# A change to a kernel

A Trainium2 kernel in raw Bass. Each change is traced through the code before it is run; then its result is given, and at the end why.

## The inputs

From the reference program:

~~~python
D_MODEL = 1024
BATCH = 1
SEQ = 1024
DEPTH = 2
N_META = 16
GRID_W = 64
N_MIXERS = 3
RMS_EPS = 1e-6
NA_HEADS = 16
NA_HEAD_DIM = D_MODEL // NA_HEADS
WIN_H = 8
WIN_W = 16
COL_QBLOCK = WIN_W
COL_KBLOCK = 2 * WIN_W
GQA_Q_HEADS = 16
GQA_KV_HEADS = 4
GQA_HEAD_DIM = D_MODEL // GQA_Q_HEADS
Q_BLOCK = 128
ROPE_THETA = 10000.0
ML_HEADS = 4
ML_QK_DIM = D_MODEL // (2 * ML_HEADS)
ML_V_DIM = D_MODEL // ML_HEADS
ML_CHUNK = 64
FFN_RAW = -(-8 * D_MODEL // 3)
FFN_HIDDEN = -(-FFN_RAW // 256) * 256
kernel_name = 'hybrid_natten_gqa_mlstm_encoder'
_drawn_inputs = setup_inputs
def setup_inputs(seed: int = 0) -> dict:
    key = jax.random.key(seed)
    ks = jax.random.split(key, 24)
    f32 = jnp.float32
    n_a = len(range(0, DEPTH, N_MIXERS))
    n_b = len(range(1, DEPTH, N_MIXERS))
    n_c = len(range(2, DEPTH, N_MIXERS))
    def w(k, shape, fan_in):
        return jax.random.normal(k, shape, f32) * (fan_in ** -0.5)
    def gain(k, shape):
        return 1.0 + 0.05 * jax.random.normal(k, shape, f32)
    gqa_cols = (GQA_Q_HEADS + 2 * GQA_KV_HEADS) * GQA_HEAD_DIM
    ml_cols = 2 * ML_HEADS * ML_QK_DIM + 2 * ML_HEADS * ML_V_DIM + 4 * ML_HEADS
    ib = 0.1 * jax.random.normal(ks[15], (n_c, 2, ML_HEADS), f32)
    fb = jnp.linspace(3.0, 6.0, ML_HEADS, dtype=f32) + 0.1 * jax.random.normal(ks[16], (n_c, 2, ML_HEADS), f32)
    c_gate_bias = jnp.stack([ib[:, 0], fb[:, 0], ib[:, 1], fb[:, 1]], axis=1)
    return {
        'x': jax.random.normal(ks[0], (BATCH, SEQ, D_MODEL), f32),
        'meta_tokens': jax.random.normal(ks[1], (N_META, D_MODEL), f32),
        'norm_mix': gain(ks[2], (DEPTH, D_MODEL)),
        'norm_ffn': gain(ks[3], (DEPTH, D_MODEL)),
        'norm_final': gain(ks[4], (D_MODEL,)),
        'a_w_qkv': w(ks[5], (n_a, D_MODEL, 3 * D_MODEL), D_MODEL),
        'a_rel_bias': 0.5 * jax.random.normal(ks[6], (n_a, NA_HEADS, 2 * WIN_H - 1, 2 * WIN_W - 1), f32),
        'a_meta_bias': 0.1 * jax.random.normal(ks[7], (n_a, NA_HEADS, N_META), f32),
        'a_w_o': w(ks[8], (n_a, D_MODEL, D_MODEL), D_MODEL),
        'b_w_qkv': w(ks[9], (n_b, D_MODEL, gqa_cols), D_MODEL),
        'b_q_norm': gain(ks[10], (n_b, GQA_HEAD_DIM)),
        'b_k_norm': gain(ks[11], (n_b, GQA_HEAD_DIM)),
        'b_w_o': w(ks[12], (n_b, D_MODEL, D_MODEL), D_MODEL),
        'c_w_in': w(ks[13], (n_c, D_MODEL, ml_cols), D_MODEL),
        'c_gate_bias': c_gate_bias,
        'c_out_norm': gain(ks[14], (n_c, ML_HEADS * ML_V_DIM)),
        'c_w_o': w(ks[17], (n_c, ML_HEADS * ML_V_DIM, D_MODEL), ML_HEADS * ML_V_DIM),
        'ffn_w1': w(ks[18], (DEPTH, D_MODEL, FFN_HIDDEN), D_MODEL),
        'ffn_w3': w(ks[19], (DEPTH, D_MODEL, FFN_HIDDEN), D_MODEL),
        'ffn_w2': w(ks[20], (DEPTH, FFN_HIDDEN, D_MODEL), FFN_HIDDEN),
    }
def setup_inputs(seed=0):
    import zlib
    import numpy as np
    out = dict(_drawn_inputs(seed))
    spreads = {}
    factors = {'norm_mix': 3.271, 'a_meta_bias': 8.0, 'b_q_norm': 8.0, 'b_k_norm': 8.0}
    for name, (base, spread) in spreads.items():
        noise = np.random.default_rng([zlib.crc32(name.encode()), seed]).standard_normal(out[name].shape)
        drawn = base * np.exp(spread * noise) if base else spread * noise
        out[name] = __import__('jax').numpy.asarray(drawn.astype(out[name].dtype))
    for name, factor in factors.items():
        out[name] = (out[name] * factor).astype(out[name].dtype)
    return out
~~~

## The kernel

This version passes the check below. Parts that the changes do not touch are left out, as marked.

~~~python
from contextlib import ExitStack
import numpy as np
import concourse.bass as bass
from concourse import mybir
from concourse.alu_op_type import AluOpType as ALU
F32 = mybir.dt.float32
F32R = mybir.dt.float32r
BF16 = mybir.dt.bfloat16
ACT = mybir.ActivationFunctionType
AX = mybir.AxisListType
P = 128
D = 1024
KC = D // P
GRID = 1024
# ... lines 15 to 17 left out
CW = 348
TP = NB * CW
BANKS = [(NB, CW), (2, 512)]
TOK = [TP, GRID]
# ... lines 22 to 24 left out
CB = 16
NJ = COLS // CB
WIN_R, WIN_C = 8, 16
WC = 32
K0 = [0, 8, 24, 32]
E0 = [16, 8, 8, 0]
WR = 12
SN = (WR + 1) * WC
KN = (ROWS + 2) * COLS
HD = 64
NH = 16
NPAIR = NH // 2
TILES = 18
VF = 5
FILL_AT = [3, 3, 2] * 3
O_FILL = [14, 15, 16, 17, 19, 20, 22]
PV_AT = [2, 5, 7, 8]
X_BANK = [6, 4]
OUTS = 4
F_BANK = [(6, 7), (5, 2), (0, 1), (3, 4)]
HID = 2816
FIT = HID // (2 * P)
# ... lines 47 to 50 left out
QB = 512
NBP = GH * GRID // (2 * QB)
KT = 9
STEPS = NBP * KT
# ... lines 55 to 59 left out
NT = [QB, QB, TP - GRID]
# ... lines 61 to 69 left out
LAG = 2
# ... lines 71 to 76 stand in the diff
    es = ExitStack()
    with es:
        def sem(name):
            return es.enter_context(nc.semaphore(name))
        def sb(name, shape, dt, stack=None):
            return (stack or es).enter_context(nc.sbuf_tensor(name, shape, dt))
        oh_spill = nc.dram_tensor("oh_spill", (P, KC, TP), F32, kind="Internal").ap()
        ol_spill = nc.dram_tensor("ol_spill", (P, KC, TP), F32, kind="Internal").ap()
        h_spill = nc.dram_tensor("h_spill", (P, KC, TP), F32, kind="Internal").ap()
        o_spill = nc.dram_tensor("o_spill", (P, KC, TP), F32, kind="Internal").ap()
        bias_rows = nc.dram_tensor("bias_rows", (NH, CB, ARR, EW), F32, kind="Internal").ap()
        PS = es.enter_context(nc.psum_tensor("PS", [P, 8, 512], F32))
        D0, D1 = 0, 3
        OB = (5, 3)
        wraw = sb("wraw", [P, 2, 512], F32)
        wh = sb("wh", [P, 2, 512], F32R)
        wl = sb("wl", [P, 2, 512], F32R)
        rstd = sb("rstd", [P, TP], F32)
        ssq = sb("ssq", [P, TP], F32)
        ident = sb("ident", [P, P], F32)
# ... lines 97 to 103 stand in the diff
        sst = sb("sst", [P, 9], F32)
        with ExitStack() as st:
# ... lines 106 to 115 left out
        uh = sb("uh", [P, KC, TP], F32R)
        ul = sb("ul", [P, KC, TP], F32R)
        with ExitStack() as st_h:
            h = sb("h", [P, KC, TP], F32, st_h)
# ... lines 120 to 135 stand in the diff
                ol = sb("ol", [P, KC, TP], F32R, st)
            with ExitStack() as st:
                yh = sb("yh", [P, KC, TP], F32R, st)
                yl = sb("yl", [P, KC, TP], F32R, st)
                at0 = sb("at0", [P, 2, TP], F32, st)
# ... lines 141 to 148 stand in the diff
            q2 = sb("q2", [P, 2, TW], F32, st)
# ... lines 150 to 190 left out
        def taken(i):
            return 4 * (i // 3) + i % 3 + 1 + (i % 3 == 2)
# ... lines 193 to 203 left out
        s_wrd = sem("weight_ready")
        s_un = sem("unit_multiplied")
        s_df = sem("group_read")
# ... lines 207 to 212 left out
        s_ssq = sem("squares_summed")
# ... lines 214 to 225 left out
        s_silu = sem("silu_made")
        s_gh = sem("g_hi_made")
        s_gr = sem("g_ready")
        s_hsp = sem("h_spilled")
# ... lines 230 to 240 left out
        def tile_tokens(i):
            return bass.ds(2 * P * (i // 2) + i % 2, P, step=2)
# ... lines 243 to 249 stand in the diff
        w_kv = w_qkv_b[:, :, NH * HD:].rearrange("p k (s c) -> p k s c", s=2)
        w_o = [kview(A["a_w_o"][0]), kview(A["b_w_o"][0])]
        w_1 = [kview(A["ffn_w1"][l]) for l in range(2)]
        w_3 = [kview(A["ffn_w3"][l]) for l in range(2)]
        w_2 = [kview(A["ffn_w2"][l]) for l in range(2)]
# ... lines 255 to 270 left out
        s_th = sem("t_copied")
# ... lines 272 to 314 left out
        s_sr = sem("silu_scaled")
        s_grcp = sem("gqa_sums_inverted")
# ... lines 317 to 322 stand in the diff
            def fetch(n, slot, src):
                if not (isinstance(n, int) and n < 2):
                    sp.wait_ge(s_wrd, n - 1)
                if len(src.shape) == 4:
                    dst = wraw[:, slot, :].rearrange("p (k s c) -> p k s c", s=2, c=HD)
                    sp.dma_start(dst[:, :, 0, :], src[:, :, 0, :]).then_inc(s_rawk[slot], 16)
                    sp.dma_start(dst[:, :, 1, :], src[:, :, 1, :]).then_inc(s_raw[slot], 16)
# ... lines 330 to 332 left out
            def fetch_chunk(n, w, c0):
                for j in range(2):
                    fetch(n + j, j, w[:, 4 * j:4 * j + 4, bass.ds(c0, P)])
# ... lines 336 to 342 left out
            def fetch_ffn(l):
                fetch_up(U_FF[l], l, 0)
                with sp.Fori(0, FIT - 1) as i:
# ... lines 346 to 351 stand in the diff
            def load_bias(p):
                if p < 2:
                    sp.wait_ge(s_brow, 16 * CB)
                else:
                    sp.wait_ge(s_bm, 34 * (p - 1))
# ... lines 357 to 416 left out
            for m in range(2):
                fetch_chunk(U_WO[1] + 2 * m, w_o[1], P * m)
            for g in range(NG):
# ... lines 420 to 426 stand in the diff
                sp.dma_start(out_g[:, CB * (i // 2):CB * (i // 2) + CB, :]
                             .rearrange("r (c z) d -> z r c d", z=2)[i % 2],
                             fin[:, i % OUTS, :]).then_inc(s_out[i % OUTS], 16)
            for stored in s_out:
                sp.wait_ge(stored, 16 * 8 // OUTS)
        @block.gpsimd
        def _(po):
# ... lines 434 to 442 left out
            def split_pair(n, half, w=512, kv=None):
                if kv is not None:
                    for k_loaded in s_rawk:
                        po.wait_ge(k_loaded, 16 * (kv + 1))
                split(n, 0, half + 1, w)
                split(n + 1, 1, half + 1, w)
            def split_ffn(l):
                n0 = U_FF[l]
                with po.Fori(0, 4) as i:
                    split_pair(2 * i + n0, i + n0 // 2)
                with po.Fori(0, FIT - 1) as i:
                    for q in range(4):
                        split_pair(16 * i + (n0 + 8 + 2 * q), 8 * i + (n0 // 2 + 4 + q))
                    for q in range(4):
# ... lines 457 to 462 stand in the diff
            def split_unit(n):
                split(n, n % 2, n // 2 + 1)
            nc.gpsimd.memset(vt[:, :, :], 0.0).then_inc(s_zero, 1)
            po.wait_ge(s_pad, 3)
            for n in range(4):
                split_unit(n)
            po.wait_ge(s_hsp, 16 * KC)
# ... lines 470 to 576 left out
            for g in range(NG):
                for s in range(STEPS):
# ... lines 579 to 582 left out
                    if n == 0 and kt == KT - 1:
                        split_pair(U_WO[1], U_WO[1] // 2)
                    if s in L_AT and g + 1 < NG:
                        po.wait_ge(s_pacc, PADD * n + min(kt, PADD))
# ... lines 587 to 593 stand in the diff
                nb, cw = BANKS[l]
                pe.wait_ge(s_wrd, n + 1)
                for i, k in enumerate(ks_):
                    w0 = P * (k % 4)
# ... lines 598 to 606 left out
                if done:
                    mm.then_inc(s_un, 1)
            def dense(n, set_, xh, xl, need, l=0):
                pe.wait_ge(s_df, need)
                for j in range(2):
                    unit(n + j, j, set_, xh, xl, range(4 * j, 4 * j + 4), j == 0, j == 1, l)
# ... lines 613 to 628 stand in the diff
                    mm = nc.tensor.matmul(PS[:, set_ + c, 0:cw], w, x[:, c * cw:(c + 1) * cw],
                                          start=True, stop=True)
                return mm
            def spread_first():
                pe.wait_ge(s_rs, 1)
                for i in range(9):
                    n = P if i < 8 else TP - GRID
                    mm = nc.tensor.matmul(PS[:, D1 + i // 4, P * (i % 4):P * (i % 4) + n],
                                          ssv[:, i:i + 1].to_broadcast([P, P]), ident[:, 0:n],
                                          start=True, stop=True)
                mm.then_inc(s_st, 1)
            def stat(k):
# ... lines 641 to 646 stand in the diff
                def up(n, g, first=0):
                    for b in range(2):
                        for q, set_ in ((0, D0), (1, D1)):
                            if first and not b and not q:
                                dense_of_new_u(n, 2 * l + 1, g - 2, l)
                                continue
# ... lines 653 to 659 stand in the diff
                up(ub, gb, 1)
                with pe.Fori(0, FIT // 2) as i:
# ... lines 662 to 1002 left out
            for s in range(NG * STEPS - LAG, NG * STEPS):
# ... lines 1004 to 1012 stand in the diff
            mm.then_inc(s_st, 1)
# ... lines 1014 to 1026 left out
        def _(act):
            def squares(k, m, buf, sem_, need):
                act.wait_ge(sem_, need)
                if m >= 2:
                    act.wait_ge(s_acc, (KC - 1) * (k - 1) + m - 1)
                t = TOK[k // 3]
                nc.scalar.activation(buf[:, m % 2, 0:t], h[:, m, 0:t], ACT.Square).then_inc(s_sq, 1)
                if k == 4:
                    nc.scalar.activation(hg[:, m, :], h[:, m, 0:GRID], ACT.Copy,
                                         scale=gains[:, 4, m:m + 1]).then_inc(s_hg, 1)
                if k < 4:
                    if k == 2 and m >= 6:
                        act.wait_ge(s_un, U_FF[0] + 168 + KC)
                    nc.scalar.activation(u_hi[k][:, m, 0:t], h[:, m, 0:t], ACT.Copy,
                                         scale=gains[:, k, m:m + 1]).then_inc(s_uh, 1)
            def root(k):
                act.wait_ge(s_df, G_ST[k] + 1)
                t = TOK[k // 3]
                nc.scalar.activation(ssq[:, 0:t], rstd[:, 0:t], ACT.Sqrt).then_inc(s_rt, 1)
            def ffn(l):
                gb = G_FF[l]
                def up(g, par):
                    for b in range(2):
# ... lines 1050 to 1066 stand in the diff
                    for m in range(OR):
                        act.dma_start(oraw[:, m, 0:GRID], o_spill[:, m, 0:GRID]).then_inc(s_old[m], 16)
                for m in range(KC):
                    act.dma_start(h[:, m, :], h_spill[:, m, :]).then_inc(s_hld, 16)
                for m in range(KC if l else 0):
                    act.wait_ge(s_old[m % OR], 16 * (m // OR + 1))
                    nc.scalar.activation(oh[:, m, 0:TOK[l]], oraw[:, m % OR, 0:TOK[l]], ACT.Copy).then_inc(s_oh, 1)
# ... lines 1074 to 1283 left out
            for s in range(NG * STEPS):
# ... lines 1285 to 1299 left out
                if g + 1 < NG:
                    if at_ in H_AT:
                        hi_part(g + 1, (g + 1) % 2, H_AT.index(at_))
# ... lines 1303 to 1309 stand in the diff
            act.wait_ge(s_rs, 5)
            for i in range(8):
# ... lines 1312 to 1314 left out
                nc.scalar.activation(fin[:, i % OUTS, 0:512], PS[:, F_BANK[i % 4][0], :], ACT.Copy,
                                     scale=ssv[:, i:i + 1]).then_inc(s_fca, 1)
        @block.vector
        def _(dve):
            def add_square(k, m, buf):
                t = TOK[k // 3]
                dve.wait_ge(s_sq, KC * (k - 1) + m + 1)
                if m == 0:
                    ins = nc.vector.tensor_copy(ssq[:, 0:t], buf[:, 0, 0:t])
                else:
                    dve.wait_ge(s_acc, (KC - 1) * (k - 1) + m)
                    ins = nc.vector.tensor_tensor(ssq[:, 0:t], ssq[:, 0:t], buf[:, m % 2, 0:t], ALU.add)
                ins.then_inc(s_ssq if m == KC - 1 else s_acc, 1)
                if k < 4:
                    dve.wait_ge(s_uh, KC * k + m + 1)
                    nc.vector.scalar_tensor_tensor(u_lo[k][:, m, 0:t], h[:, m, 0:t], gains[:, k, m:m + 1],
                                                   u_hi[k][:, m, 0:t].bitcast(F32), op0=ALU.mult,
                                                   op1=ALU.subtract).then_inc(s_ur, 1)
# ... lines 1333 to 1342 left out
            def rsqrt(k, buf):
                dve.wait_ge(s_st, k + 1)
                l = k // 3
                nb, cw = BANKS[l]
                nc.vector.tensor_scalar(banks(rstd[:, 0:TOK[l]], l), PS[:, D1:D1 + nb, 0:cw], 1.0 / D, EPS,
                                        ALU.mult, ALU.add).then_inc(s_df, 1)
                if k == 2:
                    dve.wait_ge(s_df, G_GQ)
                    for j in range(3):
                        rows = slice(32 * j, 32 * j + 32)
                        nc.vector.tensor_scalar(epsx[rows, 0:NT[j]], rstd[rows, QB * j:QB * j + NT[j]], EPS, None,
                                                ALU.mult).then_inc(s_vx, 1)
                dve.wait_ge(s_rt, k + 1)
                refine(rstd[:, 0:TOK[l]], ssq[:, 0:TOK[l]], buf[:, 0, 0:TOK[l]], k).then_inc(s_rs, 1)
                dve.wait_ge(s_rs, k + 1)
# ... lines 1358 to 1362 left out
            def ffn(l):
                ub, gb = U_FF[l], G_FF[l]
                (nb, cw), tok = BANKS[l], slice(0, TOK[l])
                def up(n, g, k, par):
                    for b in range(2):
                        a3 = banks(at[l][:, b, tok], l)
                        dve.wait_ge(s_un, n + (4 * b + 2))
                        dve.wait_ge(s_gr, k + b)
                        nc.vector.tensor_tensor(a3, PS[:, D0:D0 + nb, 0:cw], banks(rstd[:, tok], l),
                                                ALU.mult).then_inc(s_df, 1)
                        dve.wait_ge(s_silu, k + (b + 1))
                        nc.vector.tensor_tensor(at[l][:, b, tok], at[l][:, b, tok], rstd[:, tok], ALU.mult).then_inc(s_sr, 1)
                        dve.wait_ge(s_sr, k + (b + 1))
# ... lines 1376 to 1382 stand in the diff
                        if m == 0:
                            dve.wait_ge(s_df, g)
                        add_to_h(m, D1 if m % 2 else D0, s_un, n + (m + 1), l)
# ... lines 1386 to 1392 left out
                dve.wait_ge(s_df, gb + 124)
                for m in range(KC):
                    add_to_h(m, D1 if m % 2 else D0, s_un, ub + 168 + m + 1, l)
# ... lines 1396 to 1403 stand in the diff
                    tok = slice(0, TOK[l])
                    nc.vector.tensor_tensor(ol[:, m, tok], oraw[:, m % OR, tok], oh[:, m, tok].bitcast(F32),
                                            ALU.subtract).then_inc(s_or, 1)
# ... lines 1407 to 1714 left out
            sum_rest(NBP * NG - 1)
# ... lines 1716 to 1722 stand in the diff
            refine(ssv[:, 0:8], ssy[:, 0:8], sst[:, 0:8], 4).then_inc(s_rs, 1)
# ... lines 1724 to 1786 left out
~~~

## The check

Each version is built for the chip and then run in the instruction-level simulator with its race detector on. The run must end, and the outputs must be finite and agree with the reference within bounds. A version can fail by a data race, a semaphore race, a deadlock, NaN or inf, wrong values, a read of memory that it has not written, or a refusal by the build. The simulator fills memory that was never written with NaN and refuses most reads of bytes that still belong to an earlier tile.

## Change 1, to the kernel above

~~~diff
--- before.py
+++ after.py
@@ -71,6 +71,14 @@
 PADD = 5
 DADD = 3
 ARR, EW = 23, 48
+OPS = 18
+SUMS = 8
+RAWS = 6
+A22, A11, A21, A12, S3 = range(5)
+ROLES = [[(0, 1, 2, 3, 4), (1, 4, 2, 5, 3)], [(0, 1, 2, 3, 4), (5, 0, 2, 4, 1)]]
+DOWN = [(5, 2, 4, 0), (3, 5, 2, 1)]
+TAIL = (0, 4, 3, 5)
+QBANK = [(0, 1, 2, 7), (5, 3, 6, 4)]
 def banks(ap, l=0):
     return ap.rearrange("p (b c) -> p b c", b=BANKS[l][0])
 def build(nc, A, C, out):
@@ -97,7 +105,6 @@
         ones = sb("ones", [P, P], F32)
         gains = sb("gains", [P, 5, KC], F32)
         gnb = sb("gnb", [P, 2], F32)
-        graw = sb("graw", [5 * KC, P], F32)
         ssx = sb("ssx", [P, 9], F32)
         ssv = sb("ssv", [P, 9], F32)
         ssy = sb("ssy", [P, 9], F32)
@@ -120,16 +127,28 @@
             with ExitStack() as st:
                 xt = sb("xt", [P, 9, D], F32, st)
                 sq_in = sb("sq_in", [P, 2, TP], F32, st)
+                graw = sb("graw", [5 * KC, P], F32, st)
             with ExitStack() as st:
                 with ExitStack() as st2:
+                    sqf1 = sb("sqf1", [P, 2, GRID], F32, st2)
+                at1 = sb("at1", [P, 2, GRID], F32, st)
+                with ExitStack() as st2:
                     fin = sb("fin", [P, OUTS, D], F32, st2)
-                at1 = sb("at1", [P, 2, TP], F32, st)
-                gh_odd = sb("gh_odd", [P, 2, TP], F32R, st)
-                gl_odd = sb("gl_odd", [P, 2, TP], F32R, st)
-                gh_even = sb("gh_even", [P, 2, TP], F32R, st)
-                gl_even = sb("gl_even", [P, 2, TP], F32R, st)
-                sqf1 = sb("sqf1", [P, 2, TP], F32, st)
-                hg = sb("hg", [P, KC, GRID], F32, st)
+                with ExitStack() as st2:
+                    bsum = sb("bsum", [P, 4, 4, 512], F32, st2)
+                ghs = sb("ghs", [P, 2, GRID], F32R, st)
+                gls = sb("gls", [P, 2, GRID], F32R, st)
+                u3 = sb("u3", [P, 512], F32, st)
+                c22 = sb("c22", [P, 512], F32, st)
+                wh2 = sb("wh2", [P, 512], F32R, st)
+                wl2 = sb("wl2", [P, 512], F32R, st)
+                upraw = sb("upraw", [P, RAWS - 2, 512], F32, st)
+                with ExitStack() as st2:
+                    hg = sb("hg", [P, KC, GRID], F32, st2)
+                    ghl = sb("ghl", [P, 2, GRID], F32R, st2)
+                    gll = sb("gll", [P, 2, GRID], F32R, st2)
+                tsh = sb("tsh", [P, 3, 4, 512], F32R, st)
+                tsl = sb("tsl", [P, 3, 4, 512], F32R, st)
             with ExitStack() as st:
                 oraw = sb("oraw", [P, OR, TP], F32, st)
                 oh = sb("oh", [P, KC, TP], F32R, st)
@@ -141,8 +160,22 @@
                 sqf0 = sb("sqf0", [P, 2, TP], F32, st)
             at, sq_ffn, sq_wo = [at0, at1], [sqf0, sqf1], [sqf0, oraw]
             u_hi, u_lo = [uh, yh, uh, uh], [ul, yl, ul, ul]
-            gh = [[uh[:, 6:8, :], uh[:, 4:6, :]], [gh_even, gh_odd]]
-            gl = [[ul[:, 6:8, :], ul[:, 4:6, :]], [gl_even, gl_odd]]
+            gh = [uh[:, 6:8, :], uh[:, 4:6, :]]
+            gl = [ul[:, 6:8, :], ul[:, 4:6, :]]
+            g2h, g2l = [ghs, ghl], [gls, gll]
+            s1, u2 = ssq[:, 0:512], ssq[:, 512:1024]
+            rb = [wraw[:, 0, :], wraw[:, 1, :]] + [upraw[:, i, :] for i in range(RAWS - 2)]
+            wh3, wl3 = [wh[:, 0, :], wh[:, 1, :], wh2[:, :]], [wl[:, 0, :], wl[:, 1, :], wl2[:, :]]
+            b12, b11, b22, b21 = (bsum[:, i, :, :] for i in range(4))
+            t3h, t3l = uh[:, 0:4, 512:1024], ul[:, 0:4, 512:1024]
+            t_hi = [tsh[:, 0, :, :], tsh[:, 1, :, :], t3h, tsh[:, 2, :, :]]
+            t_lo = [tsl[:, 0, :, :], tsl[:, 1, :, :], t3l, tsl[:, 2, :, :]]
+            t_sum = [b11, b22, b12, b21]
+            def block_of_u(t, j, n):
+                return t[:, 4 * j:4 * j + 4, 512 * n:512 * n + 512]
+            operands = [(t_hi[3], t_lo[3]), (block_of_u(uh, 0, 0), block_of_u(ul, 0, 0)), (t_hi[1], t_lo[1]),
+                        (t_hi[0], t_lo[0]), (t_hi[2], t_lo[2]), (block_of_u(uh, 1, 0), block_of_u(ul, 1, 0)),
+                        (block_of_u(uh, 1, 1), block_of_u(ul, 1, 1))]
         with ExitStack() as st:
             keys = sb("keys", [P, 2, KN], F32, st)
             vals = sb("vals", [P, TP], F32, st)
@@ -243,7 +276,10 @@
         U_NA, U_WO, U_FF, U_GQ = 0, [48, 264], [64, 280], 240
         G_NA, G_GQ = 1, 167
         G_WO, G_FF = [25, G_GQ], [34, G_GQ + 9]
-        G_ST = [0, 33, 166, G_FF[1] - 1, G_FF[1] + 132]
+        G_ST = [0, 33, 166, G_FF[1] - 1, G_FF[1] + 10]
+        U_S, ITS = U_FF[1] + 8, FIT - 2
+        U_L = U_S + OPS * ITS
+        K1 = 2 * FIT
         def kview(ap):
             return ap.rearrange("(k p) c -> p k c", p=P)
         w_qkv, w_qkv_b = kview(A["a_w_qkv"][0]), kview(A["b_w_qkv"][0])
@@ -317,6 +353,25 @@
         s_pacc = sem("gqa_p_added_by_pool")
         s_dacc = sem("gqa_p_added_by_dve")
         s_sum = sem("gqa_sums_done")
+        s_hgt = sem("u_of_ffn1_made")
+        s_tt = sem("u_block_sum_made")
+        s_th = sem("u_block_sum_hi_made")
+        s_tl = sem("u_block_sum_ready")
+        s_xr = [sem(f"up_raw{i}_loaded") for i in range(RAWS)]
+        s_sum = sem("weight_block_sum_made")
+        s_xhi = sem("product_weight_hi_made")
+        s_snap = sem("first_product_copied")
+        s_u2 = sem("two_products_added")
+        s_u3 = sem("three_products_added")
+        s_c22 = sem("block22_made")
+        s_c21 = sem("block21_made")
+        s_c12 = sem("block12_made")
+        s_c11 = sem("block11_read")
+        s_b22 = sem("gated_block22_made")
+        s_ar = sem("gate_row_scaled")
+        s_gm = sem("gated_row_made")
+        s_dn = sem("down_unit_multiplied")
+        s_ha = sem("down_unit_added")
         block = es.enter_context(nc.Block())
         @block.sync
         def _(sp):
@@ -346,6 +401,53 @@
                     fetch_up(16 * i + (U_FF[l] + 8), l, i + 1)
                     fetch_down(16 * i + (U_FF[l] + 16), l, i)
                 fetch_down(U_FF[l] + 168, l, FIT - 1)
+            def fetch_products():
+                w = [w_1[1], w_3[1]]
+                def block_of(r, need, q, it, b, j):
+                    sp.wait_ge(s_wrd, need)
+                    sp.dma_start(rb[r].rearrange("p (k c) -> p k c", c=P),
+                                 w[q][:, 4 * j:4 * j + 4, bass.ds(2 * P * it + P * b, P)]).then_inc(s_xr[r], 16)
+                def down(r, need, it, d):
+                    sp.wait_ge(s_wrd, need)
+                    sp.dma_start(rb[r].rearrange("p (k c) -> p k c", c=2 * P),
+                                 w_2[1][:, bass.ds(2 * it, 2), 2 * P * d:2 * P * d + 2 * P]).then_inc(s_xr[r], 16)
+                def first(n, it):
+                    r = ROLES[0][0]
+                    block_of(r[A22], n - 7, 0, it, 1, 1)
+                    block_of(r[A11], n - 4, 0, it, 0, 0)
+                    block_of(r[A21], n - 3, 0, it, 1, 0)
+                    block_of(r[A12], n - 2, 0, it, 0, 1)
+                def rest(n, i):
+                    r, d = ROLES[0][1], DOWN[0]
+                    down(d[3], n + 3, i, 3)
+                    down(d[1], n + 4, i, 1)
+                    down(d[2], n + 5, i, 2)
+                    block_of(r[A22], n + 7, 1, i + 1, 1, 1)
+                    block_of(r[A12], n + 8, 1, i + 1, 0, 1)
+                    block_of(r[A21], n + 9, 1, i + 1, 1, 0)
+                    block_of(r[A11], n + 10, 1, i + 1, 0, 0)
+                for b in (1, 0):
+                    fetch_chunk(U_FF[1] + 4 * (1 - b), w_1[1], P * b)
+                    fetch_chunk(U_FF[1] + 4 * (1 - b) + 2, w_3[1], P * b)
+                sp.wait_ge(s_wrd, U_S)
+                sp.wait_ge(s_tl, 3)
+                first(U_S, 1)
+                down(DOWN[0][0], U_S, 0, 0)
+                with sp.Fori(0, ITS - 1) as i:
+                    rest(OPS * i + U_S, i)
+                    first(OPS * i + (U_S + OPS), i + 2)
+                    down(DOWN[0][0], OPS * i + (U_S + OPS), i + 1, 0)
+                rest(U_L - OPS, ITS - 1)
+                first(U_L, ITS + 1)
+                r, d = ROLES[1][1], DOWN[1]
+                block_of(r[A22], U_L, 1, ITS + 1, 1, 1)
+                block_of(r[A11], U_L + 3, 1, ITS + 1, 0, 0)
+                block_of(r[A21], U_L + 4, 1, ITS + 1, 1, 0)
+                block_of(r[A12], U_L + 5, 1, ITS + 1, 0, 1)
+                for j, need in enumerate((7, 10, 11, 12)):
+                    down(d[j], U_L + need, ITS, j)
+                for j, need in enumerate((14, 14, 15, 16)):
+                    down(TAIL[j], U_L + need, ITS + 1, j)
             def fetch_wo(l, m0=0):
                 with sp.Fori(m0, KC) as m:
                     fetch_chunk(2 * m + U_WO[l], w_o[l], P * m)
@@ -420,7 +522,7 @@
                 sp.wait_ge(s_gob, 2 * NBP * (g + 1))
                 sp.dma_start(o_spill[:, 2 * g:2 * g + 2, 0:GRID], ob2[:, :, :]).then_inc(s_osp, 16)
             fetch_wo(1, 2)
-            fetch_ffn(1)
+            fetch_products()
             for i in range(8):
                 sp.wait_ge(s_fca, i + 1)
                 sp.wait_ge(s_fcb, i + 1)
@@ -457,6 +559,40 @@
                         split_pair(16 * i + (n0 + 16 + 2 * q), 8 * i + (n0 // 2 + 8 + q), 2 * P)
                 with po.Fori(0, 4) as i:
                     split_pair(2 * i + (n0 + 168), i + (n0 // 2 + 84), 2 * P)
+            def split_products():
+                def sum_of(dst, x, y, op, c):
+                    nc.gpsimd.tensor_tensor(rb[dst], rb[x], rb[y], op).then_inc(s_sum, 1)
+                    po.wait_ge(s_sum, c)
+                def lo(o, c, r):
+                    po.wait_ge(s_xhi, c + o)
+                    nc.gpsimd.tensor_tensor(wl3[(o + 1) % 3], rb[r], wh3[(o + 1) % 3].bitcast(F32),
+                                            ALU.subtract).then_inc(s_wrd, 1)
+                def quad(o, c, s, r, loads):
+                    lo(o, c, r[A22])
+                    lo(o + 1, c, r[A11])
+                    po.wait_ge(s_xr[r[A21]], loads)
+                    sum_of(r[S3], r[A11], r[A21], ALU.subtract, s + 1)
+                    sum_of(r[A21], r[A21], r[A22], ALU.add, s + 2)
+                    sum_of(r[A11], r[A21], r[A11], ALU.subtract, s + 3)
+                    lo(o + 2, c, r[A11])
+                    lo(o + 3, c, r[A21])
+                    lo(o + 4, c, r[S3])
+                    lo(o + 5, c, r[A12])
+                    po.wait_ge(s_wrd, U_S + c + o + 5)
+                    sum_of(r[A12], r[A12], r[A11], ALU.subtract, s + 4)
+                    lo(o + 6, c, r[A12])
+                with po.Fori(0, ITS) as i:
+                    quad(1, OPS * i, SUMS * i, ROLES[0][0], 48 * i + 16)
+                    for j in range(4):
+                        lo(8 + j, OPS * i, DOWN[0][j])
+                    quad(12, OPS * i, SUMS * i + 4, ROLES[0][1], 48 * i + 48)
+                c, s = OPS * ITS, SUMS * ITS
+                quad(1, c, s, ROLES[1][0], 16 * 28)
+                quad(8, c, s + 4, ROLES[1][1], 16 * 29)
+                for j in range(4):
+                    lo(15 + j, c, DOWN[1][j])
+                for j in range(4):
+                    lo(19 + j, c, TAIL[j])
             def split_wo(l):
                 with po.Fori(1, KC) as i:
                     split_pair(2 * i + U_WO[l], i + U_WO[l] // 2)
@@ -587,7 +723,9 @@
                         lo_part(g + 1, L_AT.index(s))
                         po.wait_ge(s_gql, 5 * (g + 1) + L_AT.index(s) + 1)
             split_wo(1)
-            split_ffn(1)
+            for q in range(4):
+                split_pair(U_FF[1] + 2 * q, U_FF[1] // 2 + q)
+            split_products()
         @block.tensor
         def _(pe):
             def unit(n, slot, set_, xh, xl, ks_, first, last, l=0, ur=None, done=True, mixed=False):
@@ -613,16 +751,16 @@
             def chunks(t):
                 return [t[:, k, :] for k in range(KC)]
             uhc, ulc = chunks(uh), chunks(ul)
-            def dense_of_new_u(n, k, need, l=0):
+            def dense_of_new_u(n, k, need, l=0, set_=D0):
                 if need:
                     pe.wait_ge(s_df, need)
                 xh, xl = chunks(u_hi[k]), chunks(u_lo[k])
-                unit(n, 0, D0, xh, xl, range(0, 4), True, False, l, KC * k)
+                unit(n, 0, set_, xh, xl, range(0, 4), True, False, l, KC * k)
                 if k:
                     stat(k)
                 else:
                     spread_first()
-                unit(n + 1, 1, D0, xh, xl, range(4, 8), False, True, l, KC * k)
+                unit(n + 1, 1, set_, xh, xl, range(4, 8), False, True, l, KC * k)
             def spread(set_, w, x, l=0):
                 nb, cw = BANKS[l]
                 for c in range(nb):
@@ -641,6 +779,88 @@
                 pe.wait_ge(s_ssq, k)
                 pe.wait_ge(s_df, G_ST[k])
                 spread(D1, ones[:, :], ssq[:, :], k // 3).then_inc(s_st, 1)
+            def ffn_of_products():
+                ub, gb = U_FF[1], G_FF[1]
+                dense_of_new_u(ub, 3, gb - 2, 1, 5)
+                dense(ub + 2, D1, uhc, ulc, gb, 1)
+                dense(ub + 4, 5, uhc, ulc, gb + 1, 1)
+                pe.wait_ge(s_gm, 1)
+                dense(ub + 6, D1, uhc, ulc, gb + 1, 1)
+                def product(n, o, j, bank, first):
+                    pe.wait_ge(s_wrd, n + o)
+                    (xh, xl), a, b = operands[j], wh3[(o + 1) % 3], wl3[(o + 1) % 3]
+                    for k in range(4):
+                        for ti, (w, x) in enumerate(((a, xh), (a, xl), (b, xh))):
+                            mm = nc.tensor.matmul(PS[:, bank, :], w[:, P * k:P * k + P], x[:, k, :],
+                                                  start=(first and k == 0 and ti == 0),
+                                                  stop=(k == 3 and ti == 2), skip_group_check=True)
+                    mm.then_inc(s_un, 1)
+                def quad(n, o, t, banks_, adds=None):
+                    a, b, c, d = banks_
+                    if adds is not None:
+                        pe.wait_ge(s_ha, adds + 7)
+                    product(n, o, 0, d, True)
+                    if adds is not None:
+                        pe.wait_ge(s_ha, adds + 8)
+                    product(n, o + 1, 1, a, True)
+                    product(n, o + 2, 2, b, True)
+                    product(n, o + 3, 3, c, True)
+                    pe.wait_ge(s_u2, t)
+                    product(n, o + 4, 4, b, False)
+                    pe.wait_ge(s_snap, t)
+                    product(n, o + 5, 5, a, False)
+                    pe.wait_ge(s_c22, t)
+                    product(n, o + 6, 6, c, False)
+                def down(n, o, d, g, at_, sets):
+                    pe.wait_ge(s_wrd, n + o)
+                    a, b = wh3[(o + 1) % 3], wl3[(o + 1) % 3]
+                    for j in range(2):
+                        m = 2 * d + j
+                        sets(m)
+                        set_ = at_[j]
+                        for k in range(2):
+                            w0 = 2 * P * k + P * j
+                            xh, xl = g2h[g][:, k, :], g2l[g][:, k, :]
+                            for ti, (w, x) in enumerate(((a, xh), (a, xl), (b, xh))):
+                                for e in range(2):
+                                    mm = nc.tensor.matmul(PS[:, set_ + e, :], w[:, w0:w0 + P],
+                                                          x[:, 512 * e:512 * e + 512],
+                                                          start=(k == 0 and ti == 0), stop=(k == 1 and ti == 2))
+                        mm.then_inc(s_un if j else s_dn, 1)
+                def loop_sets(i):
+                    def sets(m):
+                        if m >= 2:
+                            pe.wait_ge(s_ha, 8 * i + (m - 1))
+                    return sets
+                def last_sets(m):
+                    if m == 0:
+                        pe.wait_ge(s_silu, K1 + 2 * (ITS + 2))
+                    elif m == 1:
+                        pe.wait_ge(s_c21, 2 * (ITS + 1))
+                    else:
+                        pe.wait_ge(s_ha, 8 * ITS + m - 1)
+                def tail_sets(m):
+                    if m < 2:
+                        pe.wait_ge(s_ha, 8 * ITS + 7 + m)
+                    else:
+                        pe.wait_ge(s_df, gb + 1 + m)
+                pe.wait_ge(s_tl, 4)
+                with pe.Fori(0, ITS) as i:
+                    n = OPS * i + U_S
+                    pe.wait_ge(s_silu, 2 * i + (K1 + 2))
+                    quad(n, 1, 2 * i + 1, QBANK[0])
+                    pe.wait_ge(s_gr, 2 * i + (K1 + 2))
+                    for d in range(4):
+                        down(n, 8 + d, d, 0, (3, 5), loop_sets(i))
+                    quad(n, 12, 2 * i + 2, QBANK[1], 8 * i)
+                pe.wait_ge(s_silu, K1 + 2 * (ITS + 1))
+                quad(U_L, 1, 2 * ITS + 1, QBANK[0])
+                quad(U_L, 8, 2 * ITS + 2, QBANK[1])
+                for d in range(4):
+                    down(U_L, 15 + d, d, 0, (D0, D1), last_sets)
+                pe.wait_ge(s_gr, 2 * K1)
+                for d in range(4):
+                    down(U_L, 19 + d, d, 1, (D0, D1), tail_sets)
             def ffn(l):
                 ub, gb = U_FF[l], G_FF[l]
                 fh, fl = chunks(u_hi[2 * l + 1]), chunks(u_lo[2 * l + 1])
@@ -653,7 +873,7 @@
                             dense(n + 4 * b + 2 * q, set_, fh, fl, g + (2 * b + q - 1), l)
                 def down(n, g, k, par):
                     pe.wait_ge(s_gr, k)
-                    xh, xl = [gh[l][par][:, b, :] for b in range(2)], [gl[l][par][:, b, :] for b in range(2)]
+                    xh, xl = [gh[par][:, b, :] for b in range(2)], [gl[par][:, b, :] for b in range(2)]
                     for m in range(KC):
                         pe.wait_ge(s_df, g + (m - 1))
                         unit(n + m, m % 2, D1 if m % 2 else D0, xh, xl, range(2), True, True, l)
@@ -1004,9 +1224,9 @@
                 p_v(s)
             p_sums(NBP * NG - 1)
             proj_out(1)
-            ffn(1)
+            ffn_of_products()
             pe.wait_ge(s_ssq, 4)
-            pe.wait_ge(s_df, G_FF[1] + 132)
+            pe.wait_ge(s_df, G_FF[1] + 10)
             for i in range(8):
                 mm = nc.tensor.matmul(PS[:, 4, i:i + 1], ssq[:, tile_tokens(i)], ones[:, 0:1],
                                       start=True, stop=True)
@@ -1050,17 +1270,129 @@
                         act.wait_ge(s_df, g + (2 * b + 1))
                         nc.scalar.activation(at[l][:, b, 0:TOK[l]], at[l][:, b, 0:TOK[l]], ACT.Silu).then_inc(s_silu, 1)
                         act.wait_ge(s_df, g + (2 * b + 2))
-                        nc.scalar.activation(gh[l][par][:, b, 0:TOK[l]], at[l][:, b, 0:TOK[l]], ACT.Copy).then_inc(s_gh, 1)
+                        nc.scalar.activation(gh[par][:, b, 0:TOK[l]], at[l][:, b, 0:TOK[l]], ACT.Copy).then_inc(s_gh, 1)
                 up(gb, 0)
                 with act.Fori(0, FIT // 2) as i:
                     for s in range(2):
                         up(24 * i + (gb + 4 + 12 * s), 1 - s)
                 for m in range(KC):
                     squares(2 * l + 2, m, sq_ffn[l], s_df, gb + 125 + m)
-                    if l == 0:
-                        act.dma_start(h_spill[:, m, :], h[:, m, :]).then_inc(s_hsp, 16)
-                if l == 0:
-                    root(2)
+                    act.dma_start(h_spill[:, m, :], h[:, m, :]).then_inc(s_hsp, 16)
+                root(2)
+            def ffn_of_products():
+                gb = G_FF[1]
+                def silu(b):
+                    nc.scalar.activation(at1[:, b, :], at1[:, b, :], ACT.Silu).then_inc(s_silu, 1)
+                def block_hi(i):
+                    nc.scalar.activation(t_hi[i], t_sum[i], ACT.Copy).then_inc(s_th, 1)
+                def hi(n, o, r):
+                    act.wait_ge(s_un, n + (o - 3))
+                    nc.scalar.activation(wh3[(o + 1) % 3], rb[r], ACT.Copy).then_inc(s_xhi, 1)
+                def loaded(r, load):
+                    act.wait_ge(s_xr[r], 16 * load)
+                def snap(n, o, bank):
+                    act.wait_ge(s_un, n + o)
+                    nc.scalar.activation(s1, PS[:, bank, :], ACT.Copy).then_inc(s_snap, 1)
+                def g_hi(b, c, g):
+                    act.wait_ge(s_gm, c)
+                    nc.scalar.activation(g2h[g][:, b, :], at1[:, b, :], ACT.Copy).then_inc(s_gh, 1)
+                def gate(c, b):
+                    act.wait_ge(s_ar, c)
+                    silu(b)
+                def first_quad(n, i, s, l22, l11, l12):
+                    r = ROLES[0][0]
+                    loaded(r[A22], l22)
+                    hi(n, 1, r[A22])
+                    loaded(r[A11], l11)
+                    hi(n, 2, r[A11])
+                    act.wait_ge(s_un, n - 7)
+                    g_hi(1, 2 * i + 1, 0)
+                    act.wait_ge(s_sum, s + 3)
+                    hi(n, 3, r[A11])
+                    g_hi(0, 2 * i + 2, 0)
+                    hi(n, 4, r[A21])
+                    hi(n, 5, r[S3])
+                    snap(n, 2, QBANK[0][0])
+                    loaded(r[A12], l12)
+                    hi(n, 6, r[A12])
+                    act.wait_ge(s_sum, s + 4)
+                    hi(n, 7, r[A12])
+                act.wait_ge(s_ssq, 4)
+                for k in range(KC):
+                    for e in range(2):
+                        dst = ((b11, b12), (b21, b22))[k // 4][e]
+                        nc.scalar.activation(dst[:, k % 4, :], h[:, k, 512 * e:512 * e + 512], ACT.Copy,
+                                             scale=gains[:, 3, k:k + 1]).then_inc(s_hgt, 1)
+                act.wait_ge(s_df, gb + 1)
+                silu(1)
+                for i, c in ((0, 1), (1, 3), (3, 4)):
+                    act.wait_ge(s_tt, c)
+                    block_hi(i)
+                act.wait_ge(s_df, gb + 2)
+                silu(0)
+                act.wait_ge(s_un, U_S - 1)
+                block_hi(2)
+                act.wait_ge(s_tl, 3)
+                with act.Fori(0, ITS) as i:
+                    n, s = OPS * i + U_S, SUMS * i
+                    first_quad(n, i, s, 2 * i + 1, 2 * i + 1, i + 1)
+                    d, r = DOWN[0], ROLES[0][1]
+                    loaded(d[0], 2 * i + 1)
+                    hi(n, 8, d[0])
+                    loaded(d[1], 3 * i + 2)
+                    hi(n, 9, d[1])
+                    gate(2 * i + 1, 1)
+                    loaded(d[2], 2 * i + 1)
+                    hi(n, 10, d[2])
+                    gate(2 * i + 2, 0)
+                    loaded(d[3], 2 * i + 2)
+                    hi(n, 11, d[3])
+                    loaded(r[A22], 2 * i + 2)
+                    hi(n, 12, r[A22])
+                    loaded(r[A11], 2 * i + 2)
+                    hi(n, 13, r[A11])
+                    act.wait_ge(s_sum, s + 7)
+                    hi(n, 14, r[A11])
+                    hi(n, 15, r[A21])
+                    hi(n, 16, r[S3])
+                    snap(n, 13, QBANK[1][0])
+                    loaded(r[A12], 2 * i + 2)
+                    hi(n, 17, r[A12])
+                    act.wait_ge(s_sum, s + 8)
+                    hi(n, 18, r[A12])
+                n, s, i = U_L, SUMS * ITS, ITS
+                first_quad(n, i, s, 19, 19, 10)
+                d, r = DOWN[1], ROLES[1][1]
+                loaded(r[A22], 19)
+                hi(n, 8, r[A22])
+                loaded(r[A11], 20)
+                hi(n, 9, r[A11])
+                gate(2 * i + 1, 1)
+                act.wait_ge(s_sum, s + 7)
+                hi(n, 10, r[A11])
+                gate(2 * i + 2, 0)
+                hi(n, 11, r[A21])
+                hi(n, 12, r[S3])
+                snap(n, 9, QBANK[1][0])
+                loaded(r[A12], 19)
+                hi(n, 13, r[A12])
+                act.wait_ge(s_sum, s + 8)
+                hi(n, 14, r[A12])
+                loaded(d[0], 11)
+                hi(n, 15, d[0])
+                loaded(d[1], 20)
+                hi(n, 16, d[1])
+                g_hi(1, 2 * i + 3, 1)
+                loaded(d[2], 30)
+                hi(n, 17, d[2])
+                g_hi(0, 2 * i + 4, 1)
+                loaded(d[3], 20)
+                hi(n, 18, d[3])
+                for j, load in enumerate((21, 20, 12, 21)):
+                    loaded(TAIL[j], load)
+                    hi(n, 19 + j, TAIL[j])
+                for m in range(KC):
+                    squares(4, m, sqf1, s_df, gb + 3 + m)
             def proj_out(l):
                 if l:
                     act.wait_ge(s_osp, 16 * NG)
@@ -1303,7 +1635,7 @@
                     if kt == ROW_AT[0] + 1 and bp in V_AT:
                         v_copy(g + 1, (g + 1) % 2, V_AT.index(bp))
             proj_out(1)
-            ffn(1)
+            ffn_of_products()
             nc.scalar.activation(sst[:, 8:9], ones[:, 0:1], ACT.Sqrt).then_inc(s_rt, 1)
             act.wait_ge(s_fv, 1)
             nc.scalar.activation(ssy[:, 0:8], ssv[:, 0:8], ACT.Sqrt).then_inc(s_rt, 1)
@@ -1376,7 +1708,7 @@
                         dve.wait_ge(s_un, n + (4 * b + 4))
                         nc.vector.tensor_tensor(a3, PS[:, D1:D1 + nb, 0:cw], a3, ALU.mult).then_inc(s_df, 1)
                         dve.wait_ge(s_gh, k + (b + 1))
-                        nc.vector.tensor_tensor(gl[l][par][:, b, tok], at[l][:, b, tok], gh[l][par][:, b, tok].bitcast(F32),
+                        nc.vector.tensor_tensor(gl[par][:, b, tok], at[l][:, b, tok], gh[par][:, b, tok].bitcast(F32),
                                                 ALU.subtract).then_inc(s_gr, 1)
                 def down(n, g):
                     for m in range(KC):
@@ -1396,8 +1728,123 @@
                     if m:
                         add_square(k, m - 1, sq_ffn[l])
                 add_square(k, KC - 1, sq_ffn[l])
-                if l == 0:
-                    rsqrt(k, sq_ffn[l])
+                rsqrt(k, sq_ffn[l])
+            def ffn_of_products():
+                ub, gb = U_FF[1], G_FF[1]
+                r1 = rstd[:, 0:GRID]
+                left, right = slice(0, 512), slice(512, 1024)
+                def tt(out_, x, y, op, sem_):
+                    nc.vector.tensor_tensor(out_, x, y, op).then_inc(sem_, 1)
+                def gate_row(b, c):
+                    dve.wait_ge(s_silu, K1 + c)
+                    tt(at1[:, b, :], at1[:, b, :], r1, ALU.mult, s_sr)
+                def taken(b, set_):
+                    tt(banks(at1[:, b, :], 1), PS[:, set_:set_ + 2, :], banks(r1, 1), ALU.mult, s_df)
+                def gated(b, c, set_):
+                    dve.wait_ge(s_sr, K1 + c)
+                    tt(banks(at1[:, b, :], 1), PS[:, set_:set_ + 2, :], banks(at1[:, b, :], 1), ALU.mult, s_gm)
+                def block_lo(i, c):
+                    dve.wait_ge(s_th, c)
+                    tt(t_lo[i], t_sum[i], t_hi[i].bitcast(F32), ALU.subtract, s_tl)
+                def g_lo(b, c, g):
+                    dve.wait_ge(s_gh, K1 + c)
+                    tt(g2l[g][:, b, :], at1[:, b, :], g2h[g][:, b, :].bitcast(F32), ALU.subtract, s_gr)
+                def sums(n, o, t, banks_):
+                    a, b, c, d = banks_
+                    dve.wait_ge(s_un, n + (o + 2))
+                    dve.wait_ge(s_snap, t)
+                    tt(u2, PS[:, b, :], s1, ALU.add, s_u2)
+                    dve.wait_ge(s_un, n + (o + 4))
+                    tt(u3[:, :], PS[:, b, :], s1, ALU.add, s_u3)
+                    dve.wait_ge(s_u3, t)
+                def gate_quad(n, o, t):
+                    a, b, c, d = QBANK[0]
+                    sums(n, o, t, QBANK[0])
+                    tt(at1[:, 1, right], PS[:, c, :], u3[:, :], ALU.add, s_c22)
+                    tt(at1[:, 1, left], u3[:, :], PS[:, d, :], ALU.subtract, s_c21)
+                    dve.wait_ge(s_c22, t)
+                    dve.wait_ge(s_c21, t)
+                    tt(at1[:, 1, :], at1[:, 1, :], r1, ALU.mult, s_ar)
+                    dve.wait_ge(s_un, n + (o + 5))
+                    tt(at1[:, 0, left], PS[:, a, :], r1[:, left], ALU.mult, s_c11)
+                    dve.wait_ge(s_un, n + (o + 6))
+                    dve.wait_ge(s_u2, t)
+                    tt(at1[:, 0, right], PS[:, c, :], u2, ALU.add, s_c12)
+                    dve.wait_ge(s_c12, t)
+                    tt(at1[:, 0, right], at1[:, 0, right], r1[:, right], ALU.mult, s_ar)
+                def gated_quad(n, o, t):
+                    a, b, c, d = QBANK[1]
+                    sums(n, o, t, QBANK[1])
+                    tt(c22[:, :], PS[:, c, :], u3[:, :], ALU.add, s_c22)
+                    tt(u3[:, :], u3[:, :], PS[:, d, :], ALU.subtract, s_c21)
+                    dve.wait_ge(s_c22, t)
+                    tt(at1[:, 1, right], at1[:, 1, right], c22[:, :], ALU.mult, s_b22)
+                    dve.wait_ge(s_c21, t)
+                    tt(at1[:, 1, left], at1[:, 1, left], u3[:, :], ALU.mult, s_gm)
+                    dve.wait_ge(s_un, n + (o + 5))
+                    tt(at1[:, 0, left], at1[:, 0, left], PS[:, a, :], ALU.mult, s_c11)
+                    dve.wait_ge(s_un, n + (o + 6))
+                    dve.wait_ge(s_u2, t)
+                    tt(u2, PS[:, c, :], u2, ALU.add, s_c12)
+                    dve.wait_ge(s_c12, t)
+                    tt(at1[:, 0, right], at1[:, 0, right], u2, ALU.mult, s_gm)
+                def down(m, set_, sem_, need, done):
+                    dve.wait_ge(sem_, need)
+                    hm = banks(h[:, m, 0:GRID], 1)
+                    tt(hm, PS[:, set_:set_ + 2, :], hm, ALU.add, done)
+                def unit_sem(n, o, e, m):
+                    return (s_un, n + (o + m // 2)) if m % 2 else (s_dn, e + (m // 2 + 1))
+                dve.wait_ge(s_un, ub + 2)
+                taken(1, 5)
+                dve.wait_ge(s_hgt, 2 * KC)
+                tt(b11, b12, b11, ALU.subtract, s_tt)
+                dve.wait_ge(s_tt, 1)
+                tt(b12, b22, b12, ALU.subtract, s_tt)
+                dve.wait_ge(s_tt, 2)
+                tt(b22, b22, b11, ALU.subtract, s_tt)
+                dve.wait_ge(s_tt, 3)
+                tt(b21, b22, b21, ALU.subtract, s_tt)
+                gate_row(1, 1)
+                dve.wait_ge(s_un, ub + 4)
+                gated(1, 1, D1)
+                for j, i in enumerate((0, 1, 3)):
+                    block_lo(i, j + 1)
+                dve.wait_ge(s_un, ub + 6)
+                taken(0, 5)
+                gate_row(0, 2)
+                block_lo(2, 4)
+                dve.wait_ge(s_un, ub + 8)
+                gated(0, 2, D1)
+                with dve.Fori(0, ITS) as i:
+                    n = OPS * i + U_S
+                    g_lo(1, 2 * i + 1, 0)
+                    g_lo(0, 2 * i + 2, 0)
+                    gate_quad(n, 1, 2 * i + 1)
+                    gate_row(1, 2 * i + 3)
+                    down(0, 3, *unit_sem(n, 8, 4 * i, 0), s_ha)
+                    gate_row(0, 2 * i + 4)
+                    for m in range(1, KC):
+                        down(m, 5 if m % 2 else 3, *unit_sem(n, 8, 4 * i, m), s_ha)
+                    dve.wait_ge(s_sr, 2 * i + (K1 + 4))
+                    gated_quad(n, 12, 2 * i + 2)
+                n, i = U_L, ITS
+                g_lo(1, 2 * i + 1, 0)
+                g_lo(0, 2 * i + 2, 0)
+                gate_quad(n, 1, 2 * i + 1)
+                gate_row(1, 2 * i + 3)
+                gate_row(0, 2 * i + 4)
+                dve.wait_ge(s_sr, 2 * i + (K1 + 4))
+                gated_quad(n, 8, 2 * i + 2)
+                g_lo(1, 2 * i + 3, 1)
+                down(0, D0, *unit_sem(n, 15, 4 * i, 0), s_ha)
+                g_lo(0, 2 * i + 4, 1)
+                for m in range(1, KC):
+                    down(m, D1 if m % 2 else D0, *unit_sem(n, 15, 4 * i, m), s_ha)
+                for m in range(KC):
+                    down(m, D1 if m % 2 else D0, *unit_sem(n, 19, 4 * i + 4, m), s_df)
+                    if m:
+                        add_square(4, m - 1, sqf1)
+                add_square(4, KC - 1, sqf1)
             def proj_out(l):
                 for m in range(KC if l else 0):
                     dve.wait_ge(s_oh, m + 1)
@@ -1716,7 +2163,7 @@
             o_part(NBP * NG - 1, 0)
             o_part(NBP * NG - 1, 1)
             proj_out(1)
-            ffn(1)
+            ffn_of_products()
             dve.wait_ge(s_st, 5)
             nc.vector.tensor_scalar(ssv[:, 0:8], PS[:, 4, 0:8], 1.0 / D, EPS, ALU.mult, ALU.add).then_inc(s_fv, 1)
             dve.wait_ge(s_rt, 6)
~~~

### Trace

1. Hunks in order.
 - Constants: OPS=18, SUMS=8, RAWS=6, ROLES, DOWN, TAIL, QBANK.
 - SBUF: `graw` moves into a nested stack. `sqf1`/`at1`, then `fin`, `bsum` and the run `ghs, gls, u3, c22, wh2, wl2, upraw` are laid over one another. `hg`/`ghl`/`gll`/`tsh`/`tsl` follow.
 - Views: `rb`, `wh3`, `wl3`, `b12, b11, b22, b21`, `t_hi`, `t_lo`, `t_sum`, `operands`.
 - Unit numbers: `U_S`, `U_L`; count of `s_df`: `G_ST[4]`.
 - Semaphores: 19 name lines, among them `s_sum` and `s_th`.
 - SP: `fetch_products`. Pool: `split_products`. PE, ACT, DVE: `ffn_of_products`, used in place of `ffn(1)`.

2. Constants by hand. FIT = 2816/256 = 11, ITS = 9, U_FF[1] = 280, U_S = 288, U_L = 288+162 = 450, K1 = 22, G_FF[1] = 176. The new PE prologue makes eight units, 280 to 287, so s_un reaches 288 = U_S after it. In a loop trip, units o=1..18 bring s_un up by 18. First trip: o=1 leaves 289, o=18 leaves 306 = U_S+OPS. This assumes that unit n leaves s_un at n+1, as `dve.wait_ge(s_un, ub + 2)` after units ub and ub+1 implies. The product counts agree.

3. PSUM in quad 0, banks (0,1,2,7). Product 0 goes to bank 7, 1 to 0, 2 to 1, 3 to 2, then 4 adds to bank 1, 5 to bank 0, 6 to bank 2. Are the reads between groups ordered? Product 4 waits `s_u2` (DVE's bank 1 read), 5 waits `s_snap` (ACT's bank 0 read), 6 waits `s_c22` (DVE's bank 2 read). Each bank belongs to one group at a time, so no first matmul clears the bits of another open group. The Trainium skill's PSUM page says that the hardware allows a synchronised read in the middle of an accumulation group, so on the chip these hold.

4. Down banks in the loop: sets (3,5) cover 3,4 and 5,6, and quad 1 uses (5,3,6,4). Product 0 writes bank 4 after `adds + 7` (m=6, banks 3-4), and product 1 bank 5 after `adds + 8` (m=7, banks 5-6). Bank 3 is covered by the first wait and bank 6 by the second. The next trip's down m=0 needs banks 3 and 4 read by `gated_quad`. Its gate is `s_gr` at 2i+24, and `g_lo` follows `gated_quad` on DVE through `s_gm`, so that closes.

5. SBUF overlay in bytes per partition. `fin` is 4·1024·4 = 16 KiB. It closes, then `bsum` takes 4·4·512·4 = 32 KiB from the same place and closes too. Then come `ghs` 8 KiB, `gls` 8, `u3` 2, `c22` 2, `wh2` 2, `wl2` 2, `upraw` 8, together 32 KiB. Hence b12 lies on `ghs`, b11 on `gls`, b22 on `u3`/`c22`/`wh2`/`wl2`, b21 on `upraw`.

6. Who must finish before each overlay is overwritten?
 - b21 = t_sum[3], last read by `block_lo(3, 3)`, raising s_tl to 3. SP waits `sp.wait_ge(s_tl, 3)` before loading `upraw`: closed.
 - b22 = t_sum[1], read by the second `block_lo`. ACT waits `s_tl, 3` before `hi(n, 1)` writes wh3[2] = `wh2`: closed.
 - b11 under `gls`: written by DVE's `g_lo`, after the `s_th` waits that follow ACT's read: closed by intent.
 - b12 = t_sum[2] is read last by DVE's `block_lo(2, 4)`, which alone raises s_tl to 4.

7. Does anything hold ACT's first write of `ghs` until s_tl is 4? In trip 0, ACT runs `block_hi(2)`, `act.wait_ge(s_tl, 3)`, `hi(288, 1)` (s_un ≥ 286), `hi(288, 2)` (s_un ≥ 287), `act.wait_ge(s_un, 281)`, then `g_hi(1, 1, 0)` with `act.wait_ge(s_gm, 1)`. That writes `ghs[:, 1, :]`, bytes 4 to 8 KiB, which are rows k=2,3 of b12. s_gm reaches 1 at `gated(1, 1, D1)`, before `block_lo(2, 4)` in DVE's program.

8. Is there an indirect path? The loads behind `loaded(...)` depend on s_wrd ≥ 288 and s_tl ≥ 3. s_wrd 288 depends on Pool's split of unit 287, thus on earlier PE units. Besides Pool's splits (`s_wrd`), PE's units 286 and 287 wait only for df gb+1 and s_gm 1. PE does wait `s_tl, 4`, but only before the products, and `g_hi(1, ...)` needs no product. DVE's `gated(0, 2, D1)` raises s_gm to 2, which only `g_hi(0, 2, 0)` waits for. No path remains: `block_lo(2)` reading b12 and ACT writing `ghs` are unordered. The overlap is also likely in time: `block_lo(2)` is a 2048-element fp32 `tensor_tensor`, about 2.3 µs by the skill's VectorE page. By intent it starts when `block_hi(2)` ends, while ACT needs only the two loads and two 512-element copies before `g_hi`.

9. Names: `s_sum = sem("gqa_sums_done")` is followed by `s_sum = sem("weight_block_sum_made")`, and `s_th = sem("t_copied")` is later rebound. Closures made afterwards all see the last object. The uses of the old names lie in left-out lines. If the GQA part raises `s_sum`, then `po.wait_ge(s_sum, 1)` and `act.wait_ge(s_sum, s + 3)` pass early, Pool's `r[A21]` chain loses its ordering, and ACT reads r[A11] while Pool writes it. The same would apply to `block_lo` and `s_th`. The exact counts are not visible, but a semaphore called "gqa_sums_done" exists to be raised. The result would again be unordered accesses.

10. Other places. `sqf1` shares bytes with `at1`; `squares(4, ...)` starts at df gb+3, after DVE's last `g_lo`, so it closes. The weight ring of three, `wh3[(o+1)%3]`, is reused after `s_un ≥ n+o-3`+: for o=4 the slot's earlier product is o=1, done at n+2-1 = n+1 = n+o-3, so it closes. Operand engines: Pool touches only `rb`, `wh3` and `wl3` in SBUF, and PSUM goes to ACT and DVE only, with one PSUM input each.

11. Weighing: the b12/`ghs` pair has no ordering on printed lines under any schedule and occurs by ACT's first product trip. The rebound semaphores point to the same class slightly before or after. Deadlock is unlikely, since surplus counts only let waits pass. The forecast is that the race detector reports unordered access to SBUF at the start of the second FFN.

Verdict before the run: it fails with a data race (chance of passing: 5 in 100).

### Result

The version deadlocked.

~~~text
DeadlockException: Deadlock detected!
simulate(): machine quiescent with 23 timeline(s) still parked — deadlock:
  core 0 I-12096: parked on SemWait { wait: SyncWait { sync_type: semaphore, id: 248, ant_name: Some("gated_row_made"), wait_mode: sem_ge_imm, wait_value: Some(1), wait_reg: None }, receive_overhead_ns: 12 }
  core 0 I-15266: parked on SemWait { wait: SyncWait { sync_type: semaphore, id: 118, ant_name: Some("squares_summed"), wait_mode: sem_ge_imm, wait_value: Some(4), wait_reg: None }, receive_overhead_ns: 8 }
  core 0 I-18418: parked on SemWait { wait: SyncWait { sync_type: semaphore, id: 227, ant_name: Some("u_of_ffn1_made"), wait_mode: sem_ge_imm, wait_value: Some(16), wait_reg: None }, receive_overhead_ns: 7 }
[cut]
~~~

## Trying a fix

The message, cut after three of 23 waits, has "gated_row_made" at 1, "squares_summed" at 4 and "u_of_ffn1_made" at 16. `add_square` raises `s_ssq` once per k, so it stands at 3 when the second FFN begins; its fourth increment is `add_square(4, KC - 1, sqf1)`, after the last `down`. ACT's added `act.wait_ge(s_ssq, 4)` precedes the 16 increments of `s_hgt`. DVE therefore parks at `2 * KC`, never runs `gated(1, 1, D1)`, and PE parks on `s_gm`. A repair can wait for 3, which still orders the squares' last buffer read before `bsum` is written. Step 7's hidden `ghs` race needs ACT to wait for `s_tl` 4. Step 9's rebound `s_sum` and `s_th` likely carry earlier counts, so the new semaphores get names of their own.

~~~diff
--- before.py
+++ after.py
@@ -356,8 +356,8 @@
         s_hgt = sem("u_of_ffn1_made")
         s_tt = sem("u_block_sum_made")
-        s_th = sem("u_block_sum_hi_made")
+        s_tsum_hi = sem("u_block_sum_hi_made")
         s_tl = sem("u_block_sum_ready")
         s_xr = [sem(f"up_raw{i}_loaded") for i in range(RAWS)]
-        s_sum = sem("weight_block_sum_made")
+        s_wsum_made = sem("weight_block_sum_made")
         s_xhi = sem("product_weight_hi_made")
         s_snap = sem("first_product_copied")
@@ -562,6 +562,6 @@
             def split_products():
                 def sum_of(dst, x, y, op, c):
-                    nc.gpsimd.tensor_tensor(rb[dst], rb[x], rb[y], op).then_inc(s_sum, 1)
-                    po.wait_ge(s_sum, c)
+                    nc.gpsimd.tensor_tensor(rb[dst], rb[x], rb[y], op).then_inc(s_wsum_made, 1)
+                    po.wait_ge(s_wsum_made, c)
                 def lo(o, c, r):
                     po.wait_ge(s_xhi, c + o)
@@ -1285,5 +1285,5 @@
                     nc.scalar.activation(at1[:, b, :], at1[:, b, :], ACT.Silu).then_inc(s_silu, 1)
                 def block_hi(i):
-                    nc.scalar.activation(t_hi[i], t_sum[i], ACT.Copy).then_inc(s_th, 1)
+                    nc.scalar.activation(t_hi[i], t_sum[i], ACT.Copy).then_inc(s_tsum_hi, 1)
                 def hi(n, o, r):
                     act.wait_ge(s_un, n + (o - 3))
@@ -1308,5 +1308,5 @@
                     act.wait_ge(s_un, n - 7)
                     g_hi(1, 2 * i + 1, 0)
-                    act.wait_ge(s_sum, s + 3)
+                    act.wait_ge(s_wsum_made, s + 3)
                     hi(n, 3, r[A11])
                     g_hi(0, 2 * i + 2, 0)
@@ -1316,7 +1316,7 @@
                     loaded(r[A12], l12)
                     hi(n, 6, r[A12])
-                    act.wait_ge(s_sum, s + 4)
+                    act.wait_ge(s_wsum_made, s + 4)
                     hi(n, 7, r[A12])
-                act.wait_ge(s_ssq, 4)
+                act.wait_ge(s_ssq, 3)
                 for k in range(KC):
                     for e in range(2):
@@ -1333,5 +1333,5 @@
                 act.wait_ge(s_un, U_S - 1)
                 block_hi(2)
-                act.wait_ge(s_tl, 3)
+                act.wait_ge(s_tl, 4)
                 with act.Fori(0, ITS) as i:
                     n, s = OPS * i + U_S, SUMS * i
@@ -1352,5 +1352,5 @@
                     loaded(r[A11], 2 * i + 2)
                     hi(n, 13, r[A11])
-                    act.wait_ge(s_sum, s + 7)
+                    act.wait_ge(s_wsum_made, s + 7)
                     hi(n, 14, r[A11])
                     hi(n, 15, r[A21])
@@ -1359,5 +1359,5 @@
                     loaded(r[A12], 2 * i + 2)
                     hi(n, 17, r[A12])
-                    act.wait_ge(s_sum, s + 8)
+                    act.wait_ge(s_wsum_made, s + 8)
                     hi(n, 18, r[A12])
                 n, s, i = U_L, SUMS * ITS, ITS
@@ -1369,5 +1369,5 @@
                 hi(n, 9, r[A11])
                 gate(2 * i + 1, 1)
-                act.wait_ge(s_sum, s + 7)
+                act.wait_ge(s_wsum_made, s + 7)
                 hi(n, 10, r[A11])
                 gate(2 * i + 2, 0)
@@ -1377,5 +1377,5 @@
                 loaded(r[A12], 19)
                 hi(n, 13, r[A12])
-                act.wait_ge(s_sum, s + 8)
+                act.wait_ge(s_wsum_made, s + 8)
                 hi(n, 14, r[A12])
                 loaded(d[0], 11)
@@ -1745,5 +1745,5 @@
                     tt(banks(at1[:, b, :], 1), PS[:, set_:set_ + 2, :], banks(at1[:, b, :], 1), ALU.mult, s_gm)
                 def block_lo(i, c):
-                    dve.wait_ge(s_th, c)
+                    dve.wait_ge(s_tsum_hi, c)
                     tt(t_lo[i], t_sum[i], t_hi[i].bitcast(F32), ALU.subtract, s_tl)
                 def g_lo(b, c, g):
~~~

Count 3 exists before the FFN, so ACT can make `s_hgt` 16 and the prologue moves. Waiting for `s_tl` 4 adds no cycle: `block_lo(2, 4)` needs only `block_hi(2)` and `silu(0)`, both earlier on ACT. The renamed semaphores start at 0 and reach the counts that their waits name; no semaphore is added. The loop's load, unit and sum counts agree by hand. The remaining risk is an overlay or an ordering inside the product loop that the deadlock hid, so passing is somewhat likelier than not. Chance of passing: 69 in 100.

The patched version passed the check.

The run confirms that the patched version ends and passes; it was not run on a chip. No run tested the `s_tl` change or the renames alone, and the renames rest on left-out uses. The calls that raise `s_ssq` to 3 also stand partly in left-out lines; the pass bears that count out. The patch cures the fault; its `s_tl` wait also holds two `hi` copies that need only 3. The forecast's "needs only `block_hi(2)` and `silu(0)`" is false: `block_lo(2, 4)` also follows `dve.wait_ge(s_un, ub + 6)`, still without a cycle.

## Why change 1 failed

The deciding rule comes from the code: a wait must not need an increment that lies behind itself. Before the change, the printed wait for the fourth sum, PE's `pe.wait_ge(s_ssq, 4)`, stood after `ffn(1)`. A chip would hang too (not run); the Trainium skill's page "Debugging Trainium Hangs" names an unsatisfiable set of semaphore waits as a cause.

The trace in hindsight. No step visited `act.wait_ge(s_ssq, 4)`. Step 7 started ACT's first trip at `block_hi(2)` and assumed that the stream got there. Counting `ins.then_inc(s_ssq if m == KC - 1 else s_acc, 1)` up to this FFN would have shown the shortage. Step 11's "Deadlock is unlikely, since surplus counts only let waits pass" was false: one count was short.

Step 7's race is sound on the printed waits, but it lies after the deadlock, so the run never met it. The patched version closes it with `act.wait_ge(s_tl, 4)` before the loop, ahead of `g_hi(1, 2 * i + 1, 0)`.

Step 9's double names `s_sum` and `s_th` stand in the failing code; the patched version gives the new semaphores their own names, `s_wsum_made` and `s_tsum_hi`. Whether the double names would have failed was not run. Since the deadlock lies in the second FFN's prologue, they stopped nothing before it.

To carry over. When a change adds waits to an engine's stream, take each one, count the increments of its semaphore that can come before it, and check that the one it needs does not come later in a stream that this wait holds up.
